# A change to a kernel

A Trainium2 kernel in raw Bass. Each change is traced through the code before it is run; then its result is given, and at the end why.

## The inputs

From the reference program:

~~~python
D_MODEL = 2048
BATCH = 1
SEQ = 256
DEPTH = 1
CHUNK = 64
H_A = 8
DK_A = 128
DV_A = 128
D_A = H_A * DK_A
H_B = 8
DH_B = 128
D_B = H_B * DH_B
N_PAST_CHUNKS = 8
BAND = N_PAST_CHUNKS + 1
REL_FUTURE = CHUNK - 1
REL_PAST = 2 * CHUNK - 1
N_REL = REL_FUTURE + REL_PAST + 1
D_FF = -(-8 * D_MODEL // (3 * 256)) * 256
N_IN = 4 * D_A + 3 * D_B + 2 * D_MODEL
EPS = 1e-6
HEAD_DIM = 128
MIX_WIDTH = D_MODEL
NSA_HEADS = MIX_WIDTH // 2 // HEAD_DIM
NSA_KV_GROUPS = 2
NSA_HPG = NSA_HEADS // NSA_KV_GROUPS
MOBA_HEADS = MIX_WIDTH // 2 // HEAD_DIM
CMP_LEN = 32
CMP_STRIDE = 16
CMP_HIDDEN = HEAD_DIM
SEL_LEN = 64
SEL_TOPK = 16
WINDOW = 512
MOBA_BLOCK = 256
MOBA_TOPK = 3
D_FF_2 = 4 * D_MODEL
ROPE_THETA = 10000.0
NSA_Q_CHUNK = 64
MOBA_Q_CHUNK = 16
NSA_Q_W = NSA_HEADS * HEAD_DIM
NSA_KV_W = NSA_KV_GROUPS * HEAD_DIM
NSA_GATE_W = 3 * NSA_HEADS
MOBA_W = MOBA_HEADS * HEAD_DIM
IN_WIDTHS = (NSA_Q_W,) + (NSA_KV_W,) * 6 + (NSA_GATE_W, MOBA_W, MOBA_W, MOBA_W)
def setup_inputs(seed=0):
    out = dict(first_inputs(seed))
    for name, value in second_inputs(seed + 1).items():
        if name != "x":
            out[name + "_2"] = value
    return out
def setup_inputs(seed=0):
    import zlib
    import numpy as np
    out = dict(_drawn_inputs(seed))
    spreads = {}
    factors = {'b_gate': 8.0,
     'norm_mix': 5.456,
     'norm_ffn': 15.317,
     'hgrn_lb_logits': 2.867,
     'hgrn_out_gain': 7.875,
     'q_gain': 8.0,
     'k_gain': 8.0,
     'rel_bias': 22.733,
     'b_ada_2': 12.529,
     'pre_norm_mix_2': 47.143,
     'post_norm_mix_2': 200.0,
     'cmp_k_pos_2': 64.0,
     'cmp_v_pos_2': 165.602,
     'pre_norm_ffn_2': 200.0,
     'post_norm_ffn_2': 200.0,
     'cmp_k_w1_2': 4.017,
     'cmp_k_w2_2': 4.114,
     'cmp_v_w1_2': 3.511,
     'cmp_v_w2_2': 2.873}
    for name, (base, spread) in spreads.items():
        noise = np.random.default_rng([zlib.crc32(name.encode()), seed]).standard_normal(out[name].shape)
        drawn = base * np.exp(spread * noise) if base else spread * noise
        out[name] = __import__('jax').numpy.asarray(drawn.astype(out[name].dtype))
    for name, factor in factors.items():
        out[name] = (out[name] * factor).astype(out[name].dtype)
    return out
~~~

## The kernel

This version passes the check below. Parts that the changes do not touch are left out, as marked.

~~~python
from contextlib import ExitStack
import numpy as np
import concourse.bass as bass
from concourse import mybir
F32 = mybir.dt.float32
F32R = mybir.dt.float32r
U8 = mybir.dt.uint8
ACT = mybir.ActivationFunctionType
ALU = mybir.AluOpType
AX = mybir.AxisListType
ds = bass.ds
P = 128
T = 256
TT = T // P
D = 2048
KT = D // P
H = 8
# ... lines 18 to 31 left out
KU = 2
GCOL = 512
UW = KU * GCOL
NRAW = 4
NSPLIT = 4
GT = GCOL // P
# ... lines 38 to 82 left out
PHASES = {}
def plan():
    v = g = 0
    for name, groups, units in (
            ("f", 2, 8), ("q", 2, 8), ("i", 2, 8), ("g", 2, 8), ("qb", 2, 8), ("kb", 2, 8), ("vb", 2, 8),
            ("gate_a", 4, 8), ("proj_a", 4, 4), ("gate_b", 4, 8), ("proj_b", 4, 4), ("out", 4, 8), ("ffn1", 66, 4),
            ("cmp_kv", 1, 8), ("qn", 2, 8), ("selwin", 2, 8), ("moba", 6, 8), ("wo", 8, 4), ("ffn2", 48, 4)):
        PHASES[name] = (v, g)
        v += groups * units
# ... lines 92 to 98 left out
ADA = {"q_i": [p for p in HALF if p < 32], "level": range(2, 96, 4), "gate_a": range(2, 32, 4), "gate_b": range(2, 32, 4),
       "out": (),
       "ffn1_first": (), "ffn1": THIRD, "qn": [p for p in HALF if p < 16], "moba": [p for p in HALF if p < 48], "wo": (),
       "ffn2_first": range(6, 16, 3), "ffn2": [p for p in EIGHTH if p < 32]}
class Place:
    def __init__(self):
        self.u = self.v = self.g = self.a = self.j = 0
        self.ou = self.ov = self.og = self.oa = 0
        self.at, self.ada, self.looping = 0, (), False
    def phase(self, name):
        self.at, self.ada = 0, ADA[name]
    def follows(self):
        self.at += 1
        return self.at - 1 in self.ada
    def past(self):
        self.u += 1
        self.j = (self.j + 1) % 8
        self.a += self.j == 0
        return self.j == 0
    def enter(self, i, u, v, g, a=0):
        self.ou, self.ov, self.og, self.oa, self.looping = i * u, i * v, i * g, i * a, True
    def leave(self, n, u, v, g, a=0):
        self.ou = self.ov = self.og = self.oa = 0
# ... lines 122 to 126 left out
def build(nc, A, out, scratch):
    with ExitStack() as ctx:
        def sb(name, shape, dt=F32):
            return ctx.enter_context(nc.sbuf_tensor(name, shape, dt))
        sems = {}
        def S(name):
            if name not in sems:
                sems[name] = ctx.enter_context(nc.semaphore(name))
            return sems[name]
# ... lines 136 to 143 stand in the diff
        cst = sb("cst", [P, N_CONST])
        col = sb("col", [P, N_COLS])
        lmask = sb("lmask", [P, N_LEVEL * P], U8)
        ssq = sb("ssq", [P, 4, TT])
        rs = sb("rs", [P, 6, TT])
        few = sb("few", [P, 4])
        q_scale, unused, tot = few[:, 0:1], few[:, 1:2], few[:, 2:4]
        lb = sb("lb", [P, 6, H])
        rr = sb("rr", [P, 3, 2 * H])
        crow = sb("crow", [P, D])
        part = sb("part", [P, 192])
        stage = sb("stage", [P, 8])
        mod = sb("mod", [P, 96])
        modA = sb("modA", [P, 4, KT])
        stat = sb("stat", [P, 4, 3, 2])
        gates = sb("gates", [P, TT, N_GATE])
        wgh = sb("wgh", [P, KT, N_GATE], F32R)
        wgl = sb("wgl", [P, KT, N_GATE], F32R)
        acc = ctx.enter_context(nc.psum_tensor("acc", [P, 2, 2 * GCOL], F32))
        W = ctx.enter_context(nc.psum_tensor("W", [P, 4, 512], F32))
        Wf = W[:].rearrange("p a b -> p (a b)")
        def blk(i, n=1):
            return arena[:, i * BLK:int((i + n) * BLK)]
        def tiles(ap, t=T):
            return ap.rearrange("p (k t) -> p k t", t=t)
# ... lines 169 to 175 left out
        x0 = tiles(blk(0, 2))
# ... lines 177 to 188 left out
        mT = tiles(blk(0, 2))
# ... lines 190 to 194 left out
        TH = H * P
# ... lines 196 to 213 left out
        def tokens(ap):
            return ap.rearrange("p (t n) -> p t n", t=TT)
        def cols(ap, c):
            return ap[:, :, c * GCOL:(c + 1) * GCOL]
        X = tokens(blk(2, 2))
        gtmp = blk(4, 0.5)
        gt2 = tokens(gtmp)
        act32 = blk(5)
        junk = blk(6).rearrange("p (c t n) -> p c t n", c=2, t=TT)
        O = tokens(blk(0, 2))
        OB = tokens(blk(8, 2))
# ... lines 225 to 230 stand in the diff
        vwin = arena[:, 2560:3072].rearrange("p (t n) -> p t n", t=TT)
        cx = blk(9)
        cxp = [y[:].rearrange("p a b -> p (a b)")[:, 0:60 * CMP_LEN].rearrange("p (l e c) -> p l e c", e=2, c=30)
               for y in (yH, yL)]
        hidP = W[0:60, 3, 0:256].rearrange("p (k n) -> p k n", k=2)
        hidS = W[:, 3, 256:316].rearrange("p (k c) -> p k c", k=2)
        hid = arena[:, 3072:3584].rearrange("p (k g c) -> p k g c", k=2, g=2)
# ... lines 238 to 243 left out
        turns = [blk(6)] * 5 + [blk(7)] * 4
        roped = [tokens(b[:, 0:1024]) for b in turns]
        swung = [tokens(b[:, 1024:2048]) for b in turns]
        wg = blk(7)[:, 0:KT * N_GATE].rearrange("p (k n) -> p k n", k=KT)
        w2 = blk(7)[:, 384:384 + 2 * P].rearrange("p (k n) -> p k n", k=2)
        rowT = arena[0:KT, 11 * BLK:11 * BLK + P]
# ... lines 250 to 284 left out
        def pair_src(p):
            return tiles(attended[p // 4])[:, p % 4 * 2:p % 4 * 2 + 2]
# ... lines 287 to 299 left out
        def _(sp):
            pl = Place()
            def load(src, shape=None, split=True):
                s = pl.u % NRAW
                if pl.u >= NRAW:
                    sp.wait_ge(S("unit_done"), pl.u + pl.ou - NRAW + 1)
                dst = raw[:, s].rearrange("p (k n) -> p k n", k=shape or KU)
                sp.dma_start(dst, src).then_inc(landed[s], 16)
                pl.u += 1
                if split and pl.follows():
                    m, k0 = (pl.a + pl.oa) * GT + pl.j // 2, pl.j % 2 * UW
# ... lines 311 to 314 left out
            def group(w, c0, units, k0=0):
                for u in range(units):
                    load(wv[w][:, k0 + u * KU:k0 + (u + 1) * KU, c0:c0 + GCOL])
# ... lines 318 to 324 left out
            for u in range(8):
                src = A["xT"].rearrange("(k p) t -> p k t", p=P)[:, KU * u:KU * (u + 1)]
                sp.dma_start(x0[:, KU * u:KU * (u + 1)], src).then_inc(S(f"x_in{u}"), 16)
# ... lines 328 to 411 left out
            def down(i):
# ... lines 413 to 434 left out
        def _(pool):
# ... lines 436 to 454 left out
            pool.dma_start(tiles(HK), src).then_inc(S("hk_in"), 16)
# ... lines 456 to 466 left out
            pool.wait_ge(S("h_mod_lo"), 8)
            pool.memset(hid.rearrange("p k g c -> p (k g c)"), 0.0).then_inc(S("zeroed"), 1)
            def row(n):
                pool.wait_ge(S("row_sb"), n + 1)
                pool.dma_start(bass.AP(scratch.tensor, 0, [[P, KT], [1, P]]), rowT).then_inc(S("row_out"), 16)
# ... lines 472 to 479 left out
            pool.wait_ge(S("h_mod_lo"), 16)
# ... lines 481 to 484 left out
        def _(act):
            pl = Place()
            def hi():
                s, v = pl.u % NRAW, pl.v % NSPLIT
                act.wait_ge(landed[s], 16 * (pl.u // NRAW + 1) + pl.ou * (16 // NRAW))
                if pl.v >= NSPLIT:
                    act.wait_ge(S("w_used"), pl.v + pl.ov - NSPLIT + 1)
                act.activation(whi[:, v], raw[:, s], ACT.Copy).then_inc(S("w_hi"), 1)
# ... lines 493 to 496 left out
            def group(units=8, hooks={}, begin=0):
                for u in range(begin, units):
                    hi()
                    if u in hooks:
                        hooks[u]()
                pl.g += 1
            def full(g, v):
                act.wait_ge(S("w_used"), v)
# ... lines 505 to 518 left out
            def norm_hi(k, c, h32):
                act.wait_ge(S("h_ready"), 4 * (k - 1) + c + 1)
                act.activation(hH[:, 4 * c:4 * c + 4], h32[:, 4 * c:4 * c + 4], ACT.Copy).then_inc(S("h_hi"), 1)
            def modulated(index, shift):
                for u in range(8):
# ... lines 524 to 528 left out
                    ins.then_inc(S("h_mod_hi"), 1)
# ... lines 530 to 550 left out
            def evac_sig(g, v, dst, sem):
# ... lines 552 to 559 left out
            def evac_copy(g, v, dst, sem, scaled=True):
# ... lines 561 to 589 left out
            def values_copy():
                act.wait_ge(S("i_mm"), 1)
                act.activation(iav[:, 1], Wf[:, 1024:2048], ACT.Copy).then_inc(S("i_in"), 1)
# ... lines 593 to 633 left out
            def head_square(k):
                def run():
                    src = (ob, qb, kb)[k]
                    if k == 0:
                        act.wait_ge(S("o_mm"), 1)
                        act.wait_ge(S("ext_out"), 16)
                        act.activation(ob, Wf, ACT.Copy).then_inc(S("o_in"), 1)
# ... lines 641 to 656 left out
            def head_copy(k):
                def run():
                    x, g = ((qb, q_scale), (kb, V("k_gain")))[k - 1]
                    act.wait_ge(S("hn_turn"), k + 1)
                    act.activation(backward(x) if k == 1 else x.rearrange("p (j t) -> p j t", t=P),
                                   Wf.rearrange("p (j t) -> p j t", t=P), ACT.Identity, scale=g).then_inc(S("hn_done"), 1)
# ... lines 663 to 675 left out
            def att(n, n0, n1):
                if n0 <= n - 3 < n1 and jobs[n - 3][7]:
# ... lines 678 to 682 left out
                    if n - 3 in pair_of:
                        p = pair_of[n - 3]
                        act.wait_ge(S("att_y"), 2 * p + 2)
                        if p == 0:
                            act.wait_ge(S("w_used"), PHASES["gate_b"][0])
                        if p == 8:
                            act.wait_ge(S("w_used"), PHASES["wo"][0])
                        act.activation(pair_dst(p, (yH, yH, hH)), pair_src(p), ACT.Copy).then_inc(S("pair_hi"), 1)
                if n0 <= n - 2 < n1:
# ... lines 692 to 696 left out
                    act.activation(pt2[:, m % 2, 0:width], W[:, 2, 0:width], ACT.Copy).then_inc(S("att_pt"), 1)
# ... lines 698 to 718 left out
            def merged_hi(c):
                act.wait_ge(S("w_used"), PHASES["proj_b"][0])
                act.wait_ge(S("m_turn"), c + 1)
                act.activation(hH[:, 4 * c:4 * c + 4], tiles(turned), ACT.Copy).then_inc(S("m_hi"), 1)
# ... lines 723 to 756 left out
            def hi_x1(c):
                def run():
                    act.wait_ge(S("w_used"), PHASES["out"][0] + 24 + 2 * c + 2)
# ... lines 760 to 777 left out
            def ffn_sig(g, vpos):
                act.wait_ge(S("w_used"), vpos)
# ... lines 780 to 783 left out
            def ffn1(begin, down, n):
                if down:
# ... lines 786 to 788 left out
                    act.wait_ge(S("w_used"), pl.v + pl.ov - 4)
                    act.activation(yH[:, 0:GT], tiles(turned), ACT.Copy).then_inc(S("ff_hi"), 1)
# ... lines 791 to 811 left out
            act.activation(yH[:, GT:], tiles(turned), ACT.Copy).then_inc(S("ff_hi"), 1)
# ... lines 813 to 824 left out
            act.activation(wgh[:], wg[:], ACT.Copy).then_inc(S("wg_hi"), 1)
            def values(g, v, dst):
                def run():
                    act.wait_ge(S("w_used"), v)
                    act.activation(dst, tokens(acc[:, g % 2])[:, :, T:], ACT.Copy).then_inc(S("kv_in"), 1)
                return run
            def headed(e, g, dst, width=1024):
                def run():
                    act.wait_ge(S("rope_turn"), e + 1)
                    act.activation(dst, acc[:, g % 2, 0:width], ACT.Copy).then_inc(S("headed"), 1)
# ... lines 835 to 838 left out
            def row_copy(n):
                def run():
                    act.wait_ge(S("row_mm"), n + 1)
                    act.activation(rowT, W[0:KT, 2, 0:P], ACT.Copy).then_inc(S("row_sb"), 1)
                return run
            group(hooks={3: values(gg, v2 + 8, roped[0][:, :, T:]), 6: headed(0, gg, blk(0, 0.5)), 7: row_copy(0)})
            def x_hi(kind):
                def run():
                    act.wait_ge(S("cx"), kind + 1)
                    src = cx[:, kind * 1024:kind * 1024 + 960].rearrange("p (l c) -> p l c", c=30)
                    act.activation(cxp[kind][:, :, 0], src, ACT.Copy).then_inc(S("cx_hi"), 1)
# ... lines 850 to 856 left out
            def gates_sig():
                act.wait_ge(S("gates_mm"), 1)
                act.activation(gateT, W[0:N_GATE, 2, 0:T], ACT.Sigmoid).then_inc(S("gates_sig"), 1)
# ... lines 860 to 907 left out
            gw, vw = PHASES["wo"][1], PHASES["wo"][0]
# ... lines 909 to 924 left out
            def square_o(c):
                def run():
                    act.wait_ge(S("o_sum"), c + 1)
# ... lines 928 to 932 left out
            pl.phase("ffn2_first")
            square_o(2)()
            root_table()
            def half_square(t):
                act.wait_ge(S("o_half"), t + 1)
# ... lines 938 to 955 left out
            hi()
            hi()
            hi()
            half_square(1)
            half_root(4, 0, 2)
            half_root(3, 1, 3)
            mixed_squares(1)
# ... lines 963 to 970 stand in the diff
                if prev:
                    act.wait_ge(S("w_used"), pl.v + pl.ov - 4)
                    turned_hi(n, 0, yH)
                for _ in range(3 - max(0, begin - 4)):
                    hi()
                if prev:
                    turned_hi(n, 1, yH)
                for _ in range(5):
                    hi()
# ... lines 980 to 986 stand in the diff
            def second(n, downs, last=False):
                if not downs:
                    pl.phase("ffn2")
                for _ in range(4):
# ... lines 991 to 997 stand in the diff
                        if last and u in (3, 7):
                            turned_hi(n + 1, u // 4, hH)
                    pl.g += 4
            up(6, 0, False)
            second(0, False)
            up(4, 1, True)
            second(1, True)
            with act.Fori(0, 2) as i:
                pl.enter(i, 72, 64, 12, 1)
                for r in (2, 3):
                    pl.phase("ffn2")
                    up(0, i * 2 + r, True)
                    second(i * 2 + r, True)
            pl.leave(2, 72, 64, 12, 1)
            for n in (6, 7):
                pl.phase("ffn2")
                up(0, n, True)
                second(n, True, last=n == 7)
# ... lines 1016 to 1021 left out
            for c, ahead in enumerate((4, 2, 0)):
                for _ in range(ahead):
                    hi()
                act.wait_ge(S("f2_sum"), 28 + c + 1)
                token_square(5, c, O)
            act.wait_ge(S("nm_sq"), 13)
            for t in range(TT):
                act.wait_ge(S("o_half"), 2 + t + 1)
                act.activation(junk[:, 1, t], cols(O, 3)[:, t], ACT.Square, accum_out=ssq[:, 3, t:t + 1])\
                   .then_inc(S("half_sq"), 1)
                act.wait_ge(S("half_tot"), 4 + t + 1)
                act.activation(rs[:, 5, t:t + 1], tot[:, t:t + 1], ACT.Sqrt, bias=epsc, scale=1.0 / D)\
                   .then_inc(S("half_root"), 1)
        @block.tensor
        def _(pe):
# ... lines 1037 to 1046 stand in the diff
                    v = pl.v % NSPLIT
                    def products(x, w, start, stop):
                        for k in range(KU):
                            kt = k0 + u * KU + k
                            first = start and u == 0 and k == 0
                            last = stop and u == units - 1 and k == KU - 1
                            wt = w[:, v, k * GCOL:(k + 1) * GCOL]
                            for t in range(TT):
                                ins = mm(a[:, t * GCOL:(t + 1) * GCOL], x[:, kt, t * P:(t + 1) * P], wt, first, last)
                        return ins
                    pe.wait_ge(S("w_hi"), pl.v + pl.ov + 1)
                    products(xh, whi, True, False)
                    if mid:
                        mid(u)
                    products(xl, whi, False, False)
                    pe.wait_ge(S("unit_done"), pl.u + pl.ou + 1)
                    products(xh, wlo, False, True).then_inc(S("w_used"), 1)
                    pl.u += 1
                    pl.v += 1
                    if pl.follows():
                        pl.past()
# ... lines 1068 to 1077 stand in the diff
                        def products(x, w, start, stop):
                            for k in range(KU):
                                kt = u * KU + k
                                first = start and u == 0 and k == 0
                                last = stop and u == units - 1 and k == KU - 1
                                ins = mm(a[:, t * GCOL:(t + 1) * GCOL], x[:, kt, t * P:(t + 1) * P],
                                         w[:, v, k * GCOL:(k + 1) * GCOL], first, last)
                            return ins
                        if t == 0:
                            if ready:
                                ready(u)
                            pe.wait_ge(S("w_hi"), pl.v + u + 1)
                        products(xh, whi, True, False)
                        products(xl, whi, False, False)
                        if t == 0:
                            pe.wait_ge(S("unit_done"), pl.u + u + 1)
                        products(xh, wlo, False, True).then_inc(S("w_used") if t else S("first_half"), 1)
                pl.u += units
                pl.v += units
                pl.g += 1
# ... lines 1098 to 1102 left out
            def turn(src, ps, sem):
                for m in range(GT):
                    for t in range(TT):
                        ins = pe.transpose(ps[:, m * T + t * P:m * T + (t + 1) * P], src[:, t, m * P:(m + 1) * P], ident)
                ins.then_inc(S(sem), 1)
            def row_turn(n, a):
                def run():
                    pe.wait_ge(S("row_cols"), n + 1)
                    pe.transpose(W[0:KT, 2, 0:P], modA[:, a], ident).then_inc(S("row_mm"), 1)
                return run
            def busy(n, bank=2):
                for _ in range(n):
                    mm(W[:, bank, 0:P], ident, ident, True, True)
            def modulated(index, k, rs_count, odd, summed, warm):
                def chunk(c):
                    def run():
# ... lines 1119 to 1121 left out
                        turn(cols(X, c), odd if c % 2 else turned, "h_turn")
# ... lines 1123 to 1128 left out
                for t in range(TT):
                    w = rs[:, k, t:t + 1].to_broadcast([P, P])
                    ins = pe.transpose(W[:, 2, t * P:(t + 1) * P], w, ident)
# ... lines 1132 to 1134 left out
            def mod_ready(index, part):
                def run(u):
                    pe.wait_ge(S(part), 8 * (index - 2) + u + 1)
                return run
# ... lines 1139 to 1276 left out
            def pair_ready(first):
                def run(u):
                    pe.wait_ge(S("pair_lo"), first + u + 1)
# ... lines 1280 to 1314 left out
            def ffn1(n, free, down, hooks={}):
                pl.phase("ffn1" if down else "ffn1_first")
                group(8, hH, hL, free[0:1], ready=None if down else h_ready(1, "h_hi"),
                      mid=None if down else h_ready(1, "h_lo"), hooks=hooks)
# ... lines 1319 to 1321 left out
            def down1(n, free, last=False):
                pe.wait_ge(S("ff_lo"), n)
                for g in range(4):
                    if g == 2 and not last:
                        turn_act(n + 1)
                    group(2, yH, yL, free[g:g + 1] if g < 2 else (("ff_sum", (n - 1) * 4 + g - 1),),
                          k0=GT if last else 0)
# ... lines 1329 to 1350 left out
            def cmp_unit(kind, u):
                def run():
                    if u == 0:
                        pe.wait_ge(S("cx_lo"), kind + 1)
                    pe.wait_ge(S("unit_done"), pl.u + 1)
# ... lines 1356 to 1361 left out
                    ins.then_inc(S("w_used"), 1)
# ... lines 1363 to 1365 left out
            def gates_mm():
                pe.wait_ge(S("wg_lo"), 1)
                for k in range(KT):
                    o = W[0:N_GATE, 2, 0:T]
                    mm(o, wgh[:, k], hH[:, k], k == 0, False)
                    mm(o, wgh[:, k], hL[:, k], False, False)
                    ins = mm(o, wgl[:, k], hH[:, k], False, k == KT - 1)
                ins.then_inc(S("gates_mm"), 1)
            def gates_turn():
                pe.wait_ge(S("gates_sig"), 1)
                for t in range(TT):
                    ins = pe.transpose(W[:, 2, t * N_GATE:(t + 1) * N_GATE], gateT[:, t * P:(t + 1) * P],
                                       ident[0:N_GATE, 0:N_GATE])
                ins.then_inc(S("gates_turn"), 1)
            def hidden_turn():
                pe.wait_ge(S("hid_rows"), 1)
                for kind in range(2):
                    mm(hidS[:, kind], hidR[:, kind], ident[0:60, 0:30], True, False)
                    ins = mm(hidS[:, kind], hidR[:, kind], ident[0:60, 30:60], False, True)
                ins.then_inc(S("hid_sum"), 1)
            def compressed():
                pe.wait_ge(S("hid_in"), 1)
                mm(W[:, 0, 0:T], w2[:, 0], hid[:, 0].rearrange("p g c -> p (g c)"), True, True)
                for g in range(2):
                    ins = mm(W[:, 0, T + g * P:T + (g + 1) * P], hid[:, 1, g], w2[:, 1], True, True)
                ins.then_inc(S("cmp_kv"), 1)
            also_sel = {0: gates_mm, 2: rope_turn(2, gg + 2), 5: gates_turn}
            hooks = {u: also(cmp_unit(u // 4, u % 4), also_sel.get(u, lambda: None)) for u in range(8)}
# ... lines 1394 to 1418 left out
            for i, at in enumerate(((2, 3), (0, 2, 3), (0, 2, 3), (0, 2, 3))):
                hooks = {}
                for u in at:
                    hooks[u] = slot(n, N_N, N_M)
                    n += 1
                group(4, yH, yL, frees[i:i + 1], ready=pair_ready(4), hooks=hooks)
            assert n == N_M + 3
            frees = (("wo_in", 3), ("wo_in", 4), ("o_sum", 1), ("o_sum", 2))
            pl.phase("wo")
            for i in range(3):
# ... lines 1429 to 1460 stand in the diff
            steps = [0]
            def then(ins):
                steps[0] += 1
                ins.then_inc(S("dve_step"), 1)
                dve.wait_ge(S("dve_step"), steps[0])
            def lo(n=1):
                for _ in range(n):
                    s, v = pl.u % NRAW, pl.v % NSPLIT
                    dve.wait_ge(S("w_hi"), pl.v + pl.ov + 1)
                    dve.tensor_tensor(wlo[:, v], raw[:, s], whi[:, v].bitcast(F32), ALU.subtract)\
                       .then_inc(S("unit_done"), 1)
                    pl.u += 1
                    pl.v += 1
                    if pl.follows():
                        ada_unit()
            def ada_unit():
                s = pl.u % NRAW
                dve.wait_ge(landed[s], 16 * (pl.u // NRAW + 1) + pl.ou * (16 // NRAW))
                n = pl.a * 8 + pl.j
                o = stage[:, pl.j:pl.j + 1] if pl.looping else part[:, n:n + 1]
                dve.tensor_tensor_reduce(raw[:, s], raw[:, s], crow[:, pl.j % 2 * UW:(pl.j % 2 + 1) * UW], 1.0, 0.0,
                                         ALU.mult, ALU.add, o).then_inc(S("unit_done"), 1)
                if pl.looping and pl.j == 7:
                    dve.wait_ge(S("unit_done"), pl.u + pl.ou + 1)
                    dve.tensor_copy(part[:, ds((pl.a + pl.oa) * 8, 8)], stage[:]).then_inc(S("staged"), 1)
                pl.past()
            def modulation(n, c0, c1, staged):
                dve.wait_ge(S("unit_done"), pl.u)
# ... lines 1489 to 1491 left out
                then(dve.tensor_tensor(mod[:, c0:c1], halves[:, :, 0], halves[:, :, 1], ALU.add))
                then(dve.tensor_tensor(mod[:, c0:c1], mod[:, c0:c1], V("b_ada", c1 - c0, c0), ALU.add))
            def scaled(a, gain, scale, add):
                return dve.scalar_tensor_tensor(out=modA[:, a], in0=mod[:, scale:scale + 16], scalar=add,
                                                in1=V(gain, 16), op0=ALU.add, op1=ALU.mult)
            def group(units=8, hooks={}, begin=0):
                for u in range(begin, units):
                    lo()
                    if u in hooks:
                        hooks[u]()
                pl.g += 1
            def token_total(k):
                dve.wait_ge(S("nm_sq"), 4 * k)
                dve.tensor_reduce(tot, ssq[:].rearrange("p c t -> p t c"), AX.X, ALU.add).then_inc(S("nm_tot"), 1)
# ... lines 1506 to 1509 left out
            def h_low(index, h32, c):
                dve.wait_ge(S("h_hi"), 4 * (index - 1) + c + 1)
                q = slice(4 * c, 4 * c + 4)
                dve.tensor_tensor(hL[:, q], h32[:, q], hH[:, q].bitcast(F32), ALU.subtract).then_inc(S("h_lo"), 1)
            def modulated(k, index, a, shift, odd):
                rsrow = blk(0)[:, 0:T]
                def evac(u):
                    dve.wait_ge(S("h_turn"), 4 * (index - 1) + u // 2 + 1)
                    ps = odd if u // 2 % 2 else turned
                    for j in (2 * u, 2 * u + 1):
                        ins = dve.scalar_tensor_tensor(out=h32[:, j], in0=ps[:, j % 4 * T:(j % 4 + 1) * T],
                                                       scalar=modA[:, a, j:j + 1], in1=rsrow,
                                                       op0=ALU.mult, op1=ALU.mult)
                    ins.then_inc(S("h_mod"), 1)
                def low(u):
                    dve.wait_ge(S("h_mod_hi"), 8 * (index - 2) + u + 1)
# ... lines 1526 to 1528 left out
                    ins.then_inc(S("h_mod_lo"), 1)
# ... lines 1530 to 1571 left out
            dve.tensor_tensor(lb[:, 1], l1, lb[:, 2], ALU.subtract).then_inc(S("lb_step"), 1)
# ... lines 1573 to 1644 left out
            def take(l):
# ... lines 1646 to 1649 left out
                for t in range(TT):
                    if l:
                        dims = [[P, H], [2 * b, P // (2 * b)], [1, b]]
                        at = t * b
                        dst = strided(ST, TH + P - 1, [[P, H], [-2 * b, P // (2 * b)], [-1, b]]) if t else strided(ST, b, dims)
                        mask = strided(lmask[:, (l + 1) * P:(l + 2) * P], at, [[0, H]] + dims[1:])
                    else:
                        dims = [[P, H], [1, P]]
                        at = t * TH
                        dst = by_tile(ST, t)
# ... lines 1660 to 1662 left out
            def diff(l):
                if l < N_PAIRED:
                    b = 1 << l
                    mid = strided(Cb, b - 1, [[TH + 1, TT], [2 * b, TH // (2 * b)], [0, b]])
# ... lines 1667 to 1669 left out
                else:
                    v = Cb[:, 0:TH].rearrange("p (h s) -> p h s", h=H)
                    dve.tensor_tensor(dec[:, 0:TH].rearrange("p (h s) -> p h s", h=H), v,
                                      v[:, :, P - 1:P].to_broadcast([P, H, P]), ALU.subtract).then_inc(S("c_diff"), 1)
# ... lines 1674 to 1678 left out
            def decayed(l):
                def run():
                    dve.wait_ge(S("c_exp"), l + 1)
                    k, q = dec[:, 0:TH], dec[:, TH:2 * TH]
                    if l < N_PAIRED:
# ... lines 1684 to 1686 left out
                        dve.tensor_tensor(q, q, later(qa, b), ALU.mult).then_inc(S("c_done"), 1)
                    else:
                        dve.tensor_tensor(k, k, ka[:, 0:TH], ALU.mult)
                        dve.tensor_tensor(q, q, qa[:, TH:2 * TH], ALU.mult).then_inc(S("c_done"), 1)
# ... lines 1691 to 1731 left out
            def gate_lin(n, dst):
                def run():
                    g = PHASES["gate_a"][1] + n if n < 4 else PHASES["gate_b"][1] + n - 4
                    v = PHASES["gate_a"][0] + 8 * (n + 1) if n < 4 else PHASES["gate_b"][0] + 8 * (n - 3)
                    dve.wait_ge(S("w_used"), v)
# ... lines 1737 to 1783 left out
            def pair_low(p):
                dve.wait_ge(S("pair_hi"), p + 1)
                dve.tensor_tensor(pair_dst(p, (yL, yL, hL)), pair_src(p), pair_dst(p, (yH, yH, hH)).bitcast(F32),
                                  ALU.subtract).then_inc(S("pair_lo"), 1)
            def slot(n, n0, n1):
                return lambda: att(n, n0, n1)
            def by_gate_a(i):
                def run():
                    m = cols(M, i)
                    dve.wait_ge(S("gate_in"), i + 1)
                    dve.wait_ge(S("w_used"), PHASES["proj_a"][0] + 4 * (i + 1))
                    dve.tensor_tensor(m, m, tokens(acc[:, (PHASES["proj_a"][1] + i) % 2]), ALU.mult).then_inc(S("pa_in"), 1)
                return run
            def by_gate_b(i):
                def run():
                    g, m = cols(sgb, i), cols(M, i)
                    dve.wait_ge(S("gate_in"), i + 5)
                    dve.wait_ge(S("w_used"), PHASES["proj_b"][0] + 4 * (i + 1))
                    dve.tensor_tensor(g, g, tokens(acc[:, (PHASES["proj_b"][1] + i) % 2]), ALU.mult).then_inc(S("pb_in"), 1)
                    dve.wait_ge(S("pb_in"), i + 1)
                    dve.wait_ge(S("pa_in"), i + 1)
                    dve.tensor_tensor(m, m, g, ALU.add).then_inc(S("merged"), 1)
# ... lines 1806 to 1814 left out
            def merged_low(c):
                q = slice(4 * c, 4 * c + 4)
                dve.wait_ge(S("m_hi"), c + 1)
                dve.tensor_tensor(hL[:, q], tiles(turned), hH[:, q].bitcast(F32), ALU.subtract).then_inc(S("m_lo"), 1)
# ... lines 1819 to 1822 left out
            def add_x(i):
                def run():
                    if i == 0:
                        dve.wait_ge(S("x_again"), 16)
                    dve.wait_ge(S("w_used"), PHASES["out"][0] + 8 * (i + 1))
                    x = cols(X, i)
                    dve.tensor_tensor(x, x, tokens(acc[:, (PHASES["out"][1] + i) % 2]), ALU.add).then_inc(S("x1"), 1)
# ... lines 1830 to 1856 left out
            def product_low(n, q=slice(0, GT)):
                dve.wait_ge(S("ff_hi"), n)
                dve.tensor_tensor(yL[:, q], tiles(turned), yH[:, q].bitcast(F32), ALU.subtract).then_inc(S("ff_lo"), 1)
            def add_down(g, n, v):
                dve.wait_ge(S("w_used"), v)
                dve.wait_ge(S("ff_sum"), (n - 1) * 4 + g) if not isinstance(n, int) or (n - 1) * 4 + g > 0 else None
                x = cols(X, g)
                dve.tensor_tensor(x, x, tokens(acc[:, (PHASES["ffn1"][1] + g) % 2]), ALU.add).then_inc(S("ff_sum"), 1)
            def ffn1(n, begin, before, down):
# ... lines 1866 to 1882 left out
                def gated(dst, a, sem):
# ... lines 1884 to 1894 left out
                dve.wait_ge(S("w_used"), here() - 4)
# ... lines 1896 to 1930 left out
            dve.tensor_tensor(wgl[:], wg, wgh[:].bitcast(F32), ALU.subtract).then_inc(S("wg_lo"), 1)
            def rotated(e, g, v, heads=GT):
                def run():
                    dve.wait_ge(S("w_used"), v)
# ... lines 1935 to 1947 left out
                    dve.tensor_tensor(r, r, w, ALU.add).then_inc(S("roped"), 1)
                return run
            def blocks(kind):
                def run():
# ... lines 1952 to 1958 left out
                    dve.tensor_tensor(o, src, pos, ALU.add).then_inc(S("cx"), 1)
# ... lines 1960 to 1967 left out
            def hidden_rows():
                dve.wait_ge(S("w_used"), PHASES["selwin"][0] + 16)
# ... lines 1970 to 2016 left out
            def wo_add(i):
                def run():
                    dve.wait_ge(S("wo_in"), i + 1)
                    dve.wait_ge(S("w_used"), PHASES["wo"][0] + 16 + 4 * (i + 1))
                    o = cols(O, i)
                    dve.tensor_tensor(o, o, tokens(acc[:, (PHASES["wo"][1] + i) % 2]), ALU.add).then_inc(S("o_sum"), 1)
                return run
            def by_row(c, summed, rows):
                def run():
# ... lines 2026 to 2028 left out
                    dve.tensor_tensor(cols(OB, c), cols(O, c), r, ALU.mult).then_inc(S("by_row"), 1)
                return run
            group(4, hooks={3: wo_add(0)})
            for i in range(2, 4):
                group(4, hooks={2: by_row(i - 2, ("o_sum", 0), 1), 3: wo_add(i - 1)})
            pl.phase("ffn2_first")
            modulation(20, 60, 80, 9)
            then(scaled(2, "pre_ffn", 64, 1.0))
            by_row(2, ("o_sum", 0), 1)()
            used = pl.v
            dve.wait_ge(S("wo_in"), 4)
            def half_sum(t):
                dve.wait_ge(S("w_used") if t else S("first_half"), used if t else 4)
                o = cols(O, 3)[:, t]
                dve.tensor_tensor(o, o, tokens(acc[:, (PHASES["wo"][1] + 3) % 2])[:, t], ALU.add).then_inc(S("o_half"), 1)
                dve.wait_ge(S("o_half"), t + 1)
                dve.tensor_tensor(cols(OB, 3)[:, t], o, rowB[:, 3 * GCOL:4 * GCOL], ALU.mult).then_inc(S("by_row"), 1)
            def half_total(t):
                dve.tensor_reduce(tot[:, t:t + 1], ssq[:, :, t], AX.X, ALU.add).then_inc(S("half_tot"), 1)
# ... lines 2048 to 2050 left out
            def mix(t):
                dve.wait_ge(S("by_row"), 3 + t + 1)
                for c in range(4):
                    x = cols(X, c)[:, t]
                    dve.scalar_tensor_tensor(out=x, in0=cols(OB, c)[:, t], scalar=rs[:, 3, t:t + 1], in1=x,
                                             op0=ALU.mult, op1=ALU.add).then_inc(S("x_mix"), 1)
# ... lines 2057 to 2069 left out
            half_rstd(4, 0, 2)
            half_rstd(3, 1, 3)
            dve.wait_ge(S("half_rs"), 3)
            mix(1)
            lo(1)
            dve.wait_ge(S("mix_sq"), 8)
            half_total(1)
            half_rstd(4, 1, 4, "rs_in")
# ... lines 2078 to 2094 stand in the diff
                    dve.wait_ge(S("f2_sum"), (n - 1) * 4 + g)
# ... lines 2096 to 2102 stand in the diff
                    pl.phase("ffn2")
                lo(max(0, 4 - begin))
                if before:
                    add_down2(3, n - 1, here() - 4)
                if down:
                    square_low(n, 0)
                lo(3 - max(0, begin - 4))
# ... lines 2110 to 2121 stand in the diff
                        add_down2(g, n, here() - 4)
                        if last and g < 2:
                            square_low(n + 1, g, hL, hH)
            ffn2(0, 6, False, False)
            ffn2(1, 4, False, True)
            with dve.Fori(0, 2) as i:
                pl.enter(i, 72, 64, 12, 1)
                for r in (2, 3):
                    ffn2(i * 2 + r, 0, True, True)
            pl.leave(2, 72, 64, 12, 1)
            ffn2(6, 0, True, True)
            ffn2(7, 0, True, True, last=True)
# ... lines 2134 to 2136 left out
            add_down2(3, 7, pl.v - 4)
            lo(4)
            add_down2(0, 8, pl.v - 4)
            lo(4)
            add_down2(1, 8, pl.v - 4)
            by_row(0, ("f2_sum", 28), 2)()
            lo(4)
            add_down2(2, 8, pl.v - 4)
# ... lines 2145 to 2151 stand in the diff
                o, by = cols(O, 3)[:, t], cols(OB, 3)[:, t]
                dve.tensor_tensor(o, o, last_acc[:, t], ALU.add).then_inc(S("o_half"), 1)
                dve.wait_ge(S("o_half"), 2 + t + 1)
                dve.tensor_tensor(by, o, last_row, ALU.mult).then_inc(S("by_row"), 1)
                dve.wait_ge(S("nm_sq"), 14)
                dve.wait_ge(S("half_sq"), 2 + t + 1)
                dve.tensor_reduce(tot[:, t:t + 1], ssq[:, :, t], AX.X, ALU.add).then_inc(S("half_tot"), 1)
                dve.wait_ge(S("half_root"), 4 + t + 1)
# ... lines 2160 to 2162 left out
                for c in range(4):
                    x = cols(X, c)[:, t]
                    dve.scalar_tensor_tensor(out=x, in0=cols(OB, c)[:, t], scalar=rs[:, 5, t:t + 1], in1=x,
                                             op0=ALU.mult, op1=ALU.add).then_inc(S("x_done"), 1)
# ... lines 2167 to 2195 left out
~~~

## The check

Each version is built for the chip and then run in the instruction-level simulator with its race detector on. The run must end, and the outputs must be finite and agree with the reference within bounds. A version can fail by a data race, a semaphore race, a deadlock, NaN or inf, wrong values, a read of memory that it has not written, or a refusal by the build. The simulator fills memory that was never written with NaN and refuses most reads of bytes that still belong to an earlier tile.

## Change 1, to the kernel above

~~~diff
--- before.py
+++ after.py
@@ -136,8 +136,8 @@
         raw = sb("raw", [P, NRAW, UW])
         whi = sb("whi", [P, NSPLIT, UW], F32R)
         wlo = sb("wlo", [P, NSPLIT, UW], F32R)
-        hH = sb("hH", [P, KT, T], F32R)
-        hL = sb("hL", [P, KT, T], F32R)
+        hHL = sb("hHL", [P, 2, KT, T], F32R)
+        hH, hL = hHL[:, 0], hHL[:, 1]
         yH = sb("yH", [P, H, T], F32R)
         yL = sb("yL", [P, H, T], F32R)
         arena = sb("arena", [P, 11 * BLK + BLK // 2])
@@ -225,6 +225,12 @@
         rowB = blk(7)
         h32 = tiles(blk(4, 2))
         turned = Wf[:, 0:2 * GCOL]
+        UP = [W[:], acc[:].rearrange("p a (b n) -> p (a b) n", n=GCOL)]
+        DOWN = [Wf[:, 0:2 * GCOL], Wf[:, 2 * GCOL:], acc[:, 0], acc[:, 1]]
+        def act_turned(n, h):
+            if isinstance(n, int) and n == 1:
+                return tiles(acc[:, (PHASES["ffn2"][1] + h) % 2])
+            return tiles(act32[:, h * 1024:(h + 1) * 1024])
         kvc = tiles(blk(0, 0.5))
         ksel, kwin = tiles(arena[:, 1024:1536]), tiles(arena[:, 1536:2048])
         vsel = arena[:, 2048:2560].rearrange("p (t n) -> p t n", t=TT)
@@ -963,8 +969,16 @@
             half_root(4, 1, 4)
             modulated(3, 48)
             def turned_hi(n, h, dst):
-                act.wait_ge(S("f2_turn"), 2 * n - 1 + h)
-                act.activation(dst[:, 4 * h:4 * h + 4], tiles(turned), ACT.Copy).then_inc(S("f2_hi"), 1)
+                if isinstance(n, int) and n == 1:
+                    act.wait_ge(S("f2_turn"), h + 1)
+                else:
+                    act.wait_ge(S("f2_act"), 2 * n - 1 + h)
+                act.activation(dst[:, 4 * h:4 * h + 4], act_turned(n, h), ACT.Copy).then_inc(S("f2_hi"), 1)
+            def first_part(n, h):
+                if isinstance(n, int) and n == 0:
+                    act.activation(gtmp, acc[:, (pl.g + h) % 2], ACT.Relu).then_inc(S("f2_relu"), 1)
+                else:
+                    act.activation(tiles(gtmp), UP[h][:, :, T:], ACT.Copy).then_inc(S("f2_relu"), 1)
             def up(begin, n, prev):
                 for u in range(begin, 4):
                     hi()
@@ -980,7 +994,7 @@
                 act.wait_ge(S("w_used"), pl.v + pl.ov - 4)
                 if prev:
                     act.wait_ge(S("f2_act"), 2 * n)
-                act.activation(gtmp, acc[:, pl.g % 2], ACT.Relu).then_inc(S("f2_relu"), 1)
+                first_part(n, 0)
                 for _ in range(4):
                     hi()
                 pl.g += 2
@@ -991,7 +1005,7 @@
                     hi()
                 act.wait_ge(S("w_used"), pl.v + pl.ov - 4)
                 act.wait_ge(S("f2_act"), 2 * n + 1)
-                act.activation(gtmp, acc[:, (pl.g + 1) % 2], ACT.Relu).then_inc(S("f2_relu"), 1)
+                first_part(n, 1)
                 if downs:
                     for u in range(12):
                         hi()
@@ -1037,10 +1051,10 @@
             pl = Place()
             def mm(o, l, r, start, stop):
                 return pe.matmul(o, l, r, start=start, stop=stop, skip_group_check=True)
-            def group(units, xh, xl, free, k0=0, ready=None, mid=None, hooks={}):
+            def group(units, xh, xl, free, k0=0, ready=None, mid=None, hooks={}, a=None):
                 for name, value in free:
                     pe.wait_ge(S(name), value)
-                a = acc[:, pl.g % 2]
+                a = acc[:, pl.g % 2] if a is None else a
                 for u in range(units):
                     if ready:
                         ready(u)
@@ -1068,10 +1082,34 @@
                     if u in hooks:
                         hooks[u]()
                 pl.g += 1
-            def halved_group(units, xh, xl, free, ready=None):
+            def turned_group(units, o, free, hooks={}):
                 for name, value in free:
                     pe.wait_ge(S(name), value)
-                a = acc[:, pl.g % 2]
+                for u in range(units):
+                    v = pl.v % NSPLIT
+                    pe.wait_ge(S("w_hi"), pl.v + pl.ov + 1)
+                    for k in range(KU):
+                        for c in range(GT):
+                            mm(o[:, c].rearrange("p (e t) -> p e t", e=2),
+                               whi[:, v, k * GCOL + c * P:k * GCOL + (c + 1) * P], hHL[:, :, u * KU + k],
+                               u == 0 and k == 0, False)
+                    pe.wait_ge(S("unit_done"), pl.u + pl.ou + 1)
+                    for k in range(KU):
+                        for c in range(GT):
+                            ins = mm(o[:, c, 0:T], wlo[:, v, k * GCOL + c * P:k * GCOL + (c + 1) * P], hH[:, u * KU + k],
+                                     False, u == units - 1 and k == KU - 1)
+                    ins.then_inc(S("w_used"), 1)
+                    pl.u += 1
+                    pl.v += 1
+                    if pl.follows():
+                        pl.past()
+                    if u in hooks:
+                        hooks[u]()
+                pl.g += 1
+            def halved_group(units, xh, xl, free, ready=None, a=None):
+                for name, value in free:
+                    pe.wait_ge(S(name), value)
+                a = acc[:, pl.g % 2] if a is None else a
                 for t in range(TT):
                     for u in range(units):
                         v = (pl.v + u) % NSPLIT
@@ -1429,32 +1467,33 @@
                 group(4, hH, hL, frees[i:i + 1], ready=pair_ready(8))
             halved_group(4, hH, hL, frees[3:4], ready=pair_ready(8))
             later3 = modulated(3, 4, 3, acc[:, (PHASES["ffn2"][1] + 1) % 2], ("x_mix", (5, 6, 7, 8)), (16, 10, 8))
-            def turn_square(n, h):
-                pe.wait_ge(S("f2_act"), 2 * n - 1 + h)
-                if h:
-                    pe.wait_ge(S("f2_lo"), 2 * n - 1)
-                turn(tokens(act32[:, h * 1024:(h + 1) * 1024]), turned, "f2_turn")
+            def turn_first(h):
+                pe.wait_ge(S("f2_act"), 1 + h)
+                turn(tokens(act32[:, h * 1024:(h + 1) * 1024]), acc[:, (PHASES["ffn2"][1] + h) % 2], "f2_turn")
             def down2(n, free, hooks={}, last=False):
                 pe.wait_ge(S("f2_lo"), 2 * n)
                 for g in range(3 if last else 4):
-                    group(4, hH if last else yH, hL if last else yL,
-                          free[g:g + 1] if g < 2 else (("f2_sum", (n - 1) * 4 + g - 1),), hooks=hooks.get(g, {}))
+                    group(4, hH if last else yH, hL if last else yL, free[g], hooks=hooks.get(g, {}), a=DOWN[g])
                 if last:
-                    halved_group(4, hH, hL, (("f2_sum", (n - 1) * 4 + 2),))
-            def ffn2(n, free, down, last=False):
-                pl.phase("ffn2" if down else "ffn2_first")
-                turns = {1: lambda: turn_square(n, 0), 4: lambda: turn_square(n, 1)} if down else later3
-                group(8, hH, hL, free[0:1], ready=None if down else mod_ready(3, "h_mod_hi"),
-                      mid=None if down else mod_ready(3, "h_mod_lo"), hooks=turns)
-                group(8, hH, hL, free[1:2])
-                if down:
-                    hooks = {0: {2: lambda: turn_square(n + 1, 0)}, 1: {3: lambda: turn_square(n + 1, 1)}} if last else {}
-                    down2(n, (("f2_relu", 2 * n + 1), ("f2_relu", 2 * n + 2)), hooks)
-            ffn2(0, (("o_sum", 3), ("o_half", 2)), False)
-            ffn2(1, (("f2_relu", 1), ("f2_relu", 2)), True)
-            for n in range(2, 8):
-                ffn2(n, (("f2_sum", 4 * n - 5), ("f2_sum", 4 * n - 4)), True, last=n == 7)
-            down2(8, (("f2_sum", 27), ("f2_sum", 28)), {0: {0: row_turn(1, 3)}}, last=True)
+                    halved_group(4, hH, hL, free[3], a=DOWN[3])
+            def ffn2(n):
+                pl.phase("ffn2")
+                if n > 1:
+                    first, second = (("f2_sum", 4 * n - 6),), (("f2_sum", 4 * n - 4),)
+                else:
+                    first, second = (), (("f2_act", 2), ("f2_lo", 2))
+                hooks = {1: lambda: turn_first(0), 4: lambda: turn_first(1)} if n == 1 else {}
+                turned_group(8, UP[0], first, hooks=hooks)
+                turned_group(8, UP[1], second)
+                w_free, acc_free = (("f2_act", 2 * n + 1),), (("f2_act", 2 * n + 2),)
+                down2(n, (w_free, w_free, acc_free, acc_free))
+            pl.phase("ffn2_first")
+            group(8, hH, hL, (("o_sum", 3),), ready=mod_ready(3, "h_mod_hi"), mid=mod_ready(3, "h_mod_lo"), hooks=later3)
+            group(8, hH, hL, (("o_half", 2),))
+            for n in range(1, 8):
+                ffn2(n)
+            down2(8, ((("f2_sum", 25),), (("f2_sum", 26), ("row_sb", 2)), (("f2_sum", 27),), (("f2_sum", 28),)),
+                  {0: {0: row_turn(1, 3)}}, last=True)
         @block.vector
         def _(dve):
             pl = Place()
@@ -2078,17 +2117,20 @@
             dve.wait_ge(S("rs_in"), 3)
             dve.wait_ge(S("x_mix"), 8)
             modulated(4, 3, 2, 48, acc[:, (PHASES["ffn2"][1] + 1) % 2])
-            def square(n):
-                i = n[0]
-                dve.wait_ge(S("f2_relu"), n[1])
-                if not isinstance(n[1], int) or n[1] > 2:
-                    dve.wait_ge(S("f2_turn"), n[1] - 2)
+            def square(i, n, turned):
+                dve.wait_ge(S("f2_relu"), 2 * n + i + 1)
                 o = act32[:, i * 1024:(i + 1) * 1024]
-                dve.tensor_tensor(o, gtmp, gtmp, ALU.mult).then_inc(S("f2_act"), 1)
+                if turned:
+                    dve.tensor_tensor(tiles(o), UP[i][:, :, 0:T], tiles(gtmp), ALU.add).then_inc(S("f2_lin"), 1)
+                    dve.wait_ge(S("f2_lin"), 2 * n + i - 1)
+                    dve.scalar_tensor_tensor(out=o, in0=o, scalar=0.0, in1=o, op0=ALU.max, op1=ALU.mult)\
+                       .then_inc(S("f2_act"), 1)
+                else:
+                    dve.tensor_tensor(o, gtmp, gtmp, ALU.mult).then_inc(S("f2_act"), 1)
             def square_low(n, h, lo=yL, hi=yH):
                 q = slice(4 * h, 4 * h + 4)
                 dve.wait_ge(S("f2_hi"), 2 * n - 1 + h)
-                dve.tensor_tensor(lo[:, q], tiles(turned), hi[:, q].bitcast(F32), ALU.subtract).then_inc(S("f2_lo"), 1)
+                dve.tensor_tensor(lo[:, q], act_turned(n, h), hi[:, q].bitcast(F32), ALU.subtract).then_inc(S("f2_lo"), 1)
             def add_down2(g, n, v):
                 dve.wait_ge(S("w_used"), v)
                 if not isinstance(n, int) or (n - 1) * 4 + g > 0:
@@ -2096,7 +2138,7 @@
                 else:
                     dve.wait_ge(S("zeroed"), 3)
                 o = cols(O, g)
-                dve.tensor_tensor(o, o, tokens(acc[:, (PHASES["ffn2"][1] + g) % 2]), ALU.add).then_inc(S("f2_sum"), 1)
+                dve.tensor_tensor(o, o, tokens(DOWN[g]), ALU.add).then_inc(S("f2_sum"), 1)
             def ffn2(n, begin, before, down, last=False):
                 here = lambda: pl.v + pl.ov
                 if down and not begin:
@@ -2110,12 +2152,12 @@
                 if down:
                     square_low(n, 1)
                 lo(5)
-                square((0, 2 * n + 1))
+                square(0, n, down)
                 lo(4)
                 if not down:
                     pl.phase("ffn2")
                 lo(4)
-                square((1, 2 * n + 2))
+                square(1, n, down)
                 if down:
                     for g in range(3):
                         lo(4)
@@ -2145,7 +2187,7 @@
             by_row(1, ("f2_sum", 28), 2)()
             by_row(2, ("f2_sum", 28), 2)()
             dve.wait_ge(S("f2_sum"), 31)
-            last_acc = tokens(acc[:, (PHASES["ffn2"][1] + 3) % 2])
+            last_acc = tokens(DOWN[3])
             last_row = rowB[:, 3 * GCOL:4 * GCOL]
             for t in range(TT):
                 dve.wait_ge(S("w_used") if t else S("first_half"), pl.v if t else 8)
~~~

### Trace

1. Hunks in order.
- `hH`, `hL` become the two halves of one buffer `hHL`; total size is unchanged.
- `UP`, `DOWN` and `act_turned` are added: UP[0] is W's four banks, UP[1] is acc's four, DOWN is four bank pairs.
- ACT: `turned_hi` waits on `f2_turn` only for n=1, else on `f2_act`. `first_part` does Relu for n=0, else copies columns T: of UP[h] into `gtmp`.
- PE: `group` and `halved_group` take `a`. `turned_group` writes [feature, token] results. `turn_square` becomes `turn_first`. Free waits and the ffn2 loop are rewritten.
- DVE: `square` takes (i, n, turned) with new semaphore `f2_lin`. `square_low`, `add_down2` and `last_acc` change source.

2. Arithmetic of `turned_group`. The stationary operand is `whi[:, v, k*512 + c*128 : ...]`, K by 128 features. The moving operand is `hHL[:, :, kt]`, [P, 2, 256], so 512 columns fill exactly bank `o[:, c]`. Columns 0:256 get whi·hH and 256:512 get whi·hL. The wlo pass adds wlo·hH onto `o[:, c, 0:T]`. Those are the three terms of `group`. start is true at u=0, k=0 once per c, each c in its own bank, so one first-matmul clear (the Trainium skill's PSUM page: a whole 2 KiB bank) never hits another open sum. Columns T: never see a stop, but stop has no effect on the chip according to that page, and `mm` passes skip_group_check=True. The operands are F32R from SBUF, as elsewhere.

3. Feature order. Chunk c of group h is feature tile 4h+c. `dst[:, 4*h:4*h+4]` from `act_turned`, tiles of 256 tokens, matches it. The removed `turn` placed m at m*T + t*P, the same layout.

4. `square` with turned. ACT copies [P,4,256] into `tiles(gtmp)`; DVE adds one PSUM and one SBUF operand into `tiles(o)`, which is legal with a single PSUM input. f2_lin: n=1 gives counts 1, 2, and the waits 2n+i-1 are 1, 2; n=4 gives 7, 8; n=7 gives 13, 14. Then max(o,0)*o is relu squared. f2_act totals are 2n+i+1: n=0 gives 1, 2, n=1 gives 3, 4, n=7 gives 15, 16.

5. Parity. Summing the groups before ffn2 gives 14+4+4+4+4+4+66+1+2+2+6+8 = 119, odd. The n=0 results are therefore in acc[1] and acc[0]. ACT's `(pl.g + h) % 2`, with pl.g raised by 2 between, gives 1 then 0. `turn_first(h)` and `act_turned(1, h)` both use `(119 + h) % 2`, so they agree.

6. First trip, n=1. UP[0] starts with no free wait; is W idle? Its latest users are the third modulation's turns (banks 0, 1), row (bank 2) and `busy` matmuls (banks 2, 3). The n=0 group passes `mod_ready(3, "h_mod_lo")` for all 8 units, and those increments follow the DVE evacuation of `turned`. W's earlier attention contents lie behind `pair_lo`, awaited in wo. So it is idle. `turn_first(0)` after u=1 waits f2_act 1, which follows the Relu read of acc[1]; `turn_first(1)` after u=4 waits f2_act 2, after the read of acc[0]. UP[1] waits f2_act 2 and f2_lo 2; the latter follows both readers of the transposes.

7. Deadlock at n=1? ACT has converted 20 units and stops at f2_turn 1, which PE reaches after 18 units. DVE has done 20 `lo` too. Then three more conversions reach 23, and f2_turn 2 comes after unit 21. Slots need w_used 19 only. Progress holds.

8. Middle trip, n=4. UP[0] overwrites DOWN[0] and DOWN[1] of trip 3; the wait f2_sum 4n-6 = 10 is add g=1 of n=3 ((3-1)*4+1+1 = 10). UP[1] waits 12, add g=3. That add sits in DVE's ffn2(4) after `lo(4)`, needing only earlier w_used, so PE's second group is reached. ACT's `first_part(4,0)` waits eight units of w_used and f2_act 8, freeing gtmp. down2 writes W after f2_act 9, following the DVE read of W, itself after ACT's read (f2_relu 9). acc waits f2_act 10. DVE reaches that square after 20 `lo`, four units into the down part, and ACT likewise; g=0 and g=1 do not block it.

9. act32 reuse. For n≥2 ACT and DVE read act32 directly. `square(0, n)` overwrites half 0, but DVE has already passed `square_low(n, 0)` and `(n, 1)`, whose f2_hi waits follow ACT's reads. For n=1 PE's read is behind f2_turn, then f2_hi. The removed f2_turn wait in `square` is thus covered.

10. yH and hH reuse. `turned_hi(n, 0, yH)` follows `act.wait_ge(S("w_used"), pl.v + pl.ov - 4)`, past all of the previous down part. In the last trip, hH is overwritten at u=3 of the down part; ACT has by then waited for all 16 up units before `first_part(7,1)`. f2_act 15 and 16 are the right values for n+1=8.

11. Tail. `row_turn(1, 3)` runs after g=0, u=0 and writes W bank 2, inside DOWN[1], while g=0 waited only f2_sum 25. Can it overwrite trip 7's DOWN[1] before its add? down2(8) begins with f2_lo 16; `square_low(8, 1)` is issued after `add_down2(1, 7)` on DVE, a strict FIFO in which the next operation starts only once the pipe has emptied, so f2_lo 16 implies add 26. Group 1 then waits `("row_sb", 2)`, ACT's copy out of bank 2. The place of that second row copy is left out; it needs only PE's g=0. Groups 2 and 3 wait 27 and 28. `last_acc` = DOWN[3] matches the halved group.

12. Fori trips. The new waits are linear in n = i*2+r, and the isinstance tests send symbolic n to act32 and UP. PE stays unrolled; `turned_group` keeps `follows`/`past`, and phases of 16 and 32 units are unchanged.

13. Concurrent PSUM access: ACT reading UP[h] while PE writes the other four banks; DVE adding DOWN[g] while PE writes a different pair. No shared bank turned up.

14. No fault survives. The riskiest access is `row_turn` in bank 2, closed by `pe.wait_ge(S("f2_lo"), 2 * n)` with DVE order. Remaining risk is in left-out lines and the builder's view of the unstopped columns. The forecast is a pass.

Verdict before the run: it passes the check (chance of passing: 80 in 100).

### Result

The version passed the check. It also gave the right result on a Trainium2 chip.

## Why change 1 passed

A near version failed with a data race:

~~~text
RaceCondition: Single-core race (core 0)
READ(arena) without proper synchronization with prior op WRITE(arena) which is DVE instruction #1949, but this READ is only synchronized with DVE instructions through #1943.
Prior Instruction I-19814 : DVE TensorTensor wait:S[f2_relu]>=R[DVE_tmp_19811] out=[dt.float32@arena_set+10240:[[23552, 128], [1, 1024]]] in=[dt.float32@W_set:[[2048, 128], [512, 4], [1, 256]], dt.float32@arena_set+8192:[[23552, 128], [1, 1024]]] op=AluOpType.add  update:S[dve_step]++1
[cut]
~~~

From that version to this one:

~~~diff
--- before.py
+++ after.py
@@ -2122,5 +2122,6 @@
                 o = act32[:, i * 1024:(i + 1) * 1024]
                 if turned:
-                    then(dve.tensor_tensor(tiles(o), UP[i][:, :, 0:T], tiles(gtmp), ALU.add))
+                    dve.tensor_tensor(tiles(o), UP[i][:, :, 0:T], tiles(gtmp), ALU.add).then_inc(S("f2_lin"), 1)
+                    dve.wait_ge(S("f2_lin"), 2 * n + i - 1)
                     dve.scalar_tensor_tensor(out=o, in0=o, scalar=0.0, in1=o, op0=ALU.max, op1=ALU.mult)\
                        .then_inc(S("f2_act"), 1)
~~~

The easiest place to break is `square` with `turned`. One DVE instruction writes `tiles(o)` and the next reads `o` in place, and DVE issue order does not protect that: the Trainium skill's VectorE page states that the DRAIN does not make a same-engine read-after-write safe. The lines that close it are `.then_inc(S("f2_lin"), 1)` and `dve.wait_ge(S("f2_lin"), 2 * n + i - 1)`. The only `f2_lin` increment printed is one per call, from n=1 on. The wait therefore equals the call's own count: 1 and 2 at n=1, 13 and 14 at n=7. Inside `dve.Fori`, n is `i * 2 + r`, so the wait grows with each trip.

The near version used `then`, whose target `steps[0]` is a Python number fixed when the body is built. Each trip still increments `dve_step`. In the second trip the targets are the first trip's, already met, so the wait holds nothing. Its message fits: the prior write is the `add` into `arena_set+10240` (`act32`, half 0). It waits on a register value of `f2_relu`, so it sits in the loop, and it updates `dve_step`. The reader is cut; it is likely the `scalar_tensor_tensor`. The deciding rule comes from the code; the skill page shows why a wait is needed.

The trace in hindsight. The forecast was right. Step 4 decided it, with `f2_lin` counts equal to the waits 1, 2, then 7, 8, then 13, 14. Step 12 carried them through the loop ("linear in n"). Neither step named the hazard of a build-time counter under `Fori`. Step 11 states one rule too strongly: the VectorE page says that a next operation that is not held starts before the pipe has emptied, so only the FIFO order supports its claim about add 26. Recounted: 119 groups, `f2_sum` 10 and 12 at n=4, and 26 for the add that `row_turn` must follow. Step 11 leaned on a left-out line for the second row copy, and its DVE order is an inference from the DRAIN text. Step 6 leaned on left-out lines for bank 2. The pass settles the doubt about columns that never see a stop, and the chip run gave the right result as well.

To carry over. When a dependent pair of DVE instructions is added inside a `Fori` body, check that the wait between them has a target that grows with the loop variable. A helper whose target is a Python counter alone, with no term in the loop variable, waits on a constant that later trips have already met.
